# A change to a kernel

A Trainium2 kernel in raw Bass. Each change is traced through the code before it is run; then its result is given, and at the end why.

## The inputs

From the reference program:

~~~python
D_MODEL = 1024
BATCH = 1
SEQ = 512
DEPTH = 2
DEC_BATCH = 8
DEC_SEQ = 16
PAST_LEN = 256
CHUNK = 64
N_EVEN = (DEPTH + 1) // 2
N_ODD = DEPTH // 2
RMS_EPS = 1e-6
LN_EPS = 1e-5
CONF_DIM = 512
CONF_WIDTH = 31
SSD_HEADS = 8
SSD_HEAD_DIM = 64
SSD_DIM = SSD_HEADS * SSD_HEAD_DIM
SSD_STATE = 128
SSD_GROUPS = 2
SSD_CONV = 4
SSD_XBC = SSD_DIM + 2 * SSD_GROUPS * SSD_STATE
SSD_CHUNK = CHUNK
EV_PROJ = 2 * CONF_DIM + SSD_DIM + SSD_XBC + SSD_HEADS
EV_MIX = CONF_DIM + SSD_DIM
SC_DIM = 512
SC_WIDTH = 3
FOX_HEADS = 8
FOX_HEAD_DIM = 64
FOX_DIM = FOX_HEADS * FOX_HEAD_DIM
Q_BLOCK = 128
OD_PROJ = 3 * SC_DIM + 3 * FOX_DIM + FOX_HEADS
OD_MIX = SC_DIM + FOX_DIM
MEM_TOKENS = 256
MEM_HEADS = 4
MEM_HEAD_DIM = 128
MEM_DIM = MEM_HEADS * MEM_HEAD_DIM
FFN_DIM = -(-8 * D_MODEL // (3 * 256)) * 256
kernel_name = 'hybrid_stream_encoder_step'
~~~

The reference program's inputs, by name, type and shape:

~~~text
x_prompt: float32 [1, 512, 1024]
x_sample: float32 [8, 16, 1024]
state_conf_conv: float32 [1, 8, 30, 512]
state_ssd_conv: float32 [1, 8, 3, 1024]
state_ssd: float32 [1, 8, 8, 64, 128]
state_sconv: float32 [1, 8, 2, 512]
cache_fox_k: float32 [1, 8, 256, 8, 64]
cache_fox_v: float32 [1, 8, 256, 8, 64]
cache_fox_logf: float32 [1, 8, 256, 8]
cache_mem_k: float32 [2, 8, 256, 4, 128]
cache_mem_v: float32 [2, 8, 256, 4, 128]
mem_prompt: float32 [1, 256, 1024]
norm_mix_g: float32 [2, 1024]
norm_cross_g: float32 [2, 1024]
norm_mem_g: float32 [2, 1024]
norm_ffn_g: float32 [2, 1024]
ev_w_in: float32 [1, 1024, 2568]
ev_w_out: float32 [1, 1024, 1024]
conf_dw_w: float32 [1, 31, 512]
conf_dw_b: float32 [1, 512]
conf_ln_g: float32 [1, 512]
conf_ln_b: float32 [1, 512]
ssd_conv_w: float32 [1, 4, 1024]
ssd_conv_b: float32 [1, 1024]
ssd_dt_bias: float32 [1, 8]
ssd_a_log: float32 [1, 8]
ssd_d: float32 [1, 8]
ssd_norm_g: float32 [1, 512]
od_w_in: float32 [1, 1024, 3080]
od_w_out: float32 [1, 1024, 1024]
sconv_w: float32 [1, 3, 512]
fox_q_norm_g: float32 [1, 64]
fox_k_norm_g: float32 [1, 64]
fox_f_bias: float32 [1, 8]
xa_wq: float32 [2, 1024, 512]
xa_wk: float32 [2, 1024, 512]
xa_wv: float32 [2, 1024, 512]
xa_wo: float32 [2, 512, 1024]
xa_q_norm_g: float32 [2, 128]
xa_k_norm_g: float32 [2, 128]
ffn_w1: float32 [2, 1024, 2816]
ffn_w3: float32 [2, 1024, 2816]
ffn_w2: float32 [2, 2816, 1024]
~~~

## The kernel

This version passes the check below. Parts that the changes do not touch are left out, as marked.

~~~python
from contextlib import ExitStack
import numpy as np
import concourse.bass as bass
from concourse import mybir
F32 = mybir.dt.float32
F32R = mybir.dt.float32r
BF16 = mybir.dt.bfloat16
ALU = mybir.AluOpType
ACT = mybir.ActivationFunctionType
AX_X = mybir.AxisListType.X
P = 128
D = 1024
KD = D // P
SEQ, REQ, STEP = 512, 8, 16
NS = REQ * STEP
T = SEQ + NS
PAST = 256
HID = 2816
KH = HID // P
HALF = KH // 2
# ... lines 21 to 37 left out
RING = 4
WCH = 2048
# ... lines 40 to 64 left out
TILE0 = {k: v[0] for k, v in TILE.items() if k != "_"}
# ... lines 66 to 91 left out
CHUNKS, CHUNK, PIECE0 = [], {}, {"_": 0}
def _chunks(name, count, width, ends):
    CHUNK[name] = len(CHUNKS)
# ... lines 95 to 133 left out
FOX = [("prompt", j, qt) for j in range(NH // 2) for qt in reversed(range(4))]
# ... lines 135 to 149 left out
def build(nc, dram):
    ctx = ExitStack()
    with ctx:
        def sb(name, shape):
            return ctx.enter_context(nc.sbuf_tensor(name, shape, F32))
        def sem(name):
            return ctx.enter_context(nc.semaphore(name))
        const = sb("const", [P, CONST["_"]])
        par = sb("par", [P, PAR["_"]])
        def cst(name, rows=P):
            o, n = CONST[name]
            return const[0:rows, o:o + n]
        def cstb(name, rows=P):
# ... lines 163 to 167 left out
        with nc.sbuf_tensor("ring_split", [P, RING, WCH], F32R) as ring_r:
            pass
        ring = sb("ring", [P, RING, WCH])
        work = sb("work", [P, 4, T])
        sq = work[:, 0:2, :]
        with nc.sbuf_tensor("rstd_split", [P, 2, T], F32R) as rstd_r:
# ... lines 174 to 187 left out
        ARENA = 24064
        with nc.sbuf_tensor("front", [P, KD * T + ARENA], F32) as front:
            h = front[:, 0:KD * T].rearrange("p (k t) -> p k t", k=KD)
            arena = front[:, KD * T:]
        ODD = 2 * KD * T
        FQK_AT = ODD + 8 * T
        FV_AT = FQK_AT + 8 * T
        WS_AT = ODD + 2 * HALF * T
        END_AT = WS_AT + 4 * KD * P
# ... lines 197 to 201 left out
        def overlay(name, at, *shape):
            with ExitStack() as over:
                if at:
                    over.enter_context(nc.sbuf_tensor(name + "_room", [P, at], F32))
                return over.enter_context(nc.sbuf_tensor(name, [P, *shape], F32R))
        forget = overlay("forget", END_AT, SEQ)
# ... lines 208 to 214 left out
        with nc.sbuf_tensor("front_r", [P, KD * T + ARENA], F32R) as front_r:
            def split_rows(at, *shape):
                n = int(np.prod(shape))
                return front_r[:, KD * T + at:KD * T + at + n].rearrange("p (s k t) -> p s k t", s=shape[0], k=shape[1])
# ... lines 219 to 222 left out
        class Region:
            def __init__(self, at=0):
                self.at = at
            def __call__(self, *shape, rows=P):
                n = int(np.prod(shape))
                v = front[0:rows, KD * T + self.at:KD * T + self.at + n]
                self.at += n
                assert self.at <= ARENA, self.at
                names = "abcd"[:len(shape)]
                if len(shape) > 1:
                    v = v.rearrange(f"p ({' '.join(names)}) -> p {' '.join(names)}",
                                    **{c: s for c, s in zip(names[1:], shape[1:])})
                return v
# ... lines 236 to 238 left out
        scan_room = r.at
# ... lines 240 to 270 left out
        cgu = Region(r.at)(4, SC_ROW)
        r = Region(FQK_AT - KD * T)
        fqk = r(8, T)
        fv = r(NCH, 512)
        fl = r(T, rows=NH)
        f_parts = Region(FV_HI + 512 * KD - KD * T)(T)
        assert FV_HI + 512 * KD + T <= FV_AT
# ... lines 278 to 280 left out
        r = Region(-KD * T)
        kc = [r(2, 4, PAST)]
        vc = [r(2, 2, 512)]
        kc.append(r(2, 4, PAST))
        vc.append(r(2, 2, 512))
        fvr = r(2, 512, rows=STEP)
        qblk = r(REQ, 4, 2 * STEP)
        assert r.at <= ODD - KD * T
        finv = Region(END_AT + SEQ - KD * T)(REQ // 2, 2)
        r = Region()
        xq = [Region(at)(4, T) for at in (-KD * T, ODD - KD * T)]
        def caches(pair_at):
            return [(Region(at)(2, MH, MT), Region(at2)(2, 2, 512)) for at, at2 in pair_at]
# ... lines 294 to 315 stand in the diff
        fox_lo = [rstd_r, fox_low]
        def fv_low(s):
            return ring_r[:, (CHUNK["fv"] + s) % RING, :].rearrange("p (k n) -> p k n", k=KD)
        def fv_piece(i):
            half = slice(4 * (i % 2), 4 * (i % 2) + 4)
            src = ring[:, (CHUNK["fv"] + i // 2) % RING, :].rearrange("p (k n) -> p k n", k=KD)[:, half]
            return src, fv_hi[:, half, i // 2 * 256:(i // 2 + 1) * 256], fv_low(i // 2)[:, half]
        def odout_piece(i):
            at = (CHUNK["odout"] + i // 2) % RING
            src, lo = (w[:, at, :].rearrange("p (k n) -> p k n", k=KD)[:, :, i % 2 * P:(i % 2 + 1) * P]
                       for w in (ring, ring_r))
            return src, od_w[:, i % 2], lo
        wf = work[:, :, :].rearrange("p a b -> p (a b)")
        flog = wf[:, 2 * T:2 * T + REQ // 2 * KPAIR].rearrange("p (r t) -> p r t", r=REQ // 2)
        FLOG_ROWS = 64 + 32 + NH
# ... lines 331 to 335 left out
        assert 5 * 512 <= 4 * T
        G = [ctx.enter_context(nc.psum_tensor(f"G{i}", [P, 1024], F32)) for i in range(2)]
        S = ctx.enter_context(nc.psum_tensor("S", [P, 2, 512], F32))
        Q = ctx.enter_context(nc.psum_tensor("Q", [P, 2, 512], F32))
        QF = Q[:, :, :].rearrange("p a b -> p (a b)")
        HT = T // 2
        GF = [G[i][:, 512 - HT:512 + HT] for i in range(2)]
        fox_S = [S, G[0][:, :].rearrange("p (e m) -> p e m", e=2)]
        scan_X, scan_Y, scan_O, scan_S = G[0][:, 0:512], G[0][:, 512:1024], G[1][:, 0:512], G[1][:, 512:1024]
        scan_CB, scan_B, scan_E = Q[:, 0, 0:256], scan_X[:, 0:256], Q[:, 1, :]
        SF = S[:, :, :].rearrange("p a b -> p (a b)")[:, 512 - HT:512 + HT]
        def odout_out(i):
            return SF if i == 1 else GF[i % 2]
        assert TILE0["odout"] % 2 == 0
        fox_V = [G[1][:, 0:512], G[1][:, 512:1024]]
# ... lines 351 to 356 stand in the diff
            sem, ("ones_in", "const_in", "par_in", "mem_in", "pads_in"))
        x_in = [sem(f"x_in{i}") for i in range(KD // 2)]
        chunk_in = [sem(f"chunk_in{i}") for i in range(RING)]
        tile_done = sem("tile_done")
        read = [sem(f"read{i}") for i in range(2)]
        S_done, Q_done = sem("S_done"), sem("Q_done")
        S_read = [sem(f"S_read{i}") for i in range(2)]
        Q_read = [sem(f"Q_read{i}") for i in range(2)]
        act_self, dve_self = sem("act_self"), sem("dve_self")
        sq_ready, sq_used = sem("sq_ready"), sem("sq_used")
        added = sem("added")
        stat_read, rstd_ready = sem("stat_read"), sem("rstd_ready")
        applied = sem("applied")
        mk_applied, pool_self = sem("mk_applied"), sem("pool_self")
        small_ready, outs = sem("small_ready"), sem("outs")
        conv, xconv, xbc_done = sem("conv"), sem("xconv"), sem("xbc_done")
        mixed, conv_added, h_free, early_outs = map(sem, ("mixed", "conv_added", "h_free", "early_outs"))
        dt_abs, dt_log, cs_ready, de_ready = map(sem, ("dt_abs", "dt_log", "cs_ready", "de_ready"))
        state_in, gated, gn_squared, gn_added = map(sem, ("state_in", "gated", "gn_squared", "gn_added"))
        scan_x, scan_b, scan_l, scan_e, scan_y, scan_s, scan_run = map(
            sem, ("scan_x", "scan_b", "scan_l", "scan_e", "scan_y", "scan_s", "scan_run"))
        btok_ready, lm_ready, ee_ready, run_off = map(sem, ("btok_ready", "lm_ready", "ee_ready", "run_off"))
        xdt_ready, xdte_ready, pm_ready, y_read, state_ready = map(
            sem, ("xdt_ready", "xdte_ready", "pm_ready", "y_read", "state_ready"))
        skip_ready, crun_ready, run_decayed, run_state, run_added = map(
            sem, ("skip_ready", "crun_ready", "run_decayed", "run_state", "run_added"))
        forget_ready, run_zero, run_ready = map(
            sem, ("forget_ready", "run_zero", "run_ready"))
        fox_done, fox_neg, fox_exp, fox_norm = map(sem, ("fox_done", "fox_neg", "fox_exp", "fox_norm"))
        turn_done, turn_read, value_done, value_read = map(
            sem, ("turn_done", "turn_read", "value_done", "value_read"))
        neg_ready, prob_ready, qblk_ready = map(sem, ("neg_ready", "prob_ready", "qblk_ready"))
        keys_in = [sem(f"keys_in{i}") for i in range(2)]
        values_in = [sem(f"values_in{i}") for i in range(2)]
        xcache_in = [sem(f"xcache_in{i}") for i in range(4)]
        sc_out = sem("sc_out")
        sc_in, flog_in, f_abs, f_log, f_ready, gbc = map(
            sem, ("sc_in", "flog_in", "f_abs", "f_log", "f_ready", "gbc"))
# ... lines 395 to 398 left out
        def tile_wait(eng, n):
            eng.wait_ge(tile_done, n + 1)
# ... lines 401 to 406 left out
        def piece(name, u, s):
            up = name[0] != "d"
            rows = KD if up else HALF
            w = ring[:, (CHUNK[name] + u) % RING, 0:rows * (256 if up else P)].rearrange("p (k n) -> p k n", k=rows)
            src = w[:, :, s * P:(s + 1) * P] if up else w[:, s * KS:HALF if s else KS]
            KT = src.shape[1]
# ... lines 413 to 423 left out
        def _(sp):
# ... lines 425 to 427 left out
            def load(c, idx, free):
                array, _, width, _ = CHUNKS[c]
# ... lines 430 to 432 left out
                sp.dma_start(ring[:, c % RING, 0:width], dram[array][idx].rearrange("a p n -> (a p) n"))\
                    .then_inc(chunk_in[c % RING], 16)
# ... lines 435 to 444 left out
            def short_conv_states():
                sp.wait_ge(sc_in, 16 * 4)
                for j in range(4):
                    read_wait(sp, TILE0["cgu"] + 2 * j + 1)
                    sp.dma_start(dram["o_sc_p"][:, j], cgu[:, j, SEQ:SEQ + SW - 1]).then_inc(sc_out, 16)
# ... lines 450 to 472 left out
        def _(pool):
# ... lines 474 to 532 left out
            def low_part(q):
                pool.wait_ge(high, PIECE0["cgu"] + q + 1)
                name, u, s = PIECES1[q]
                src, hi, lo = piece(name, u, s)
# ... lines 537 to 596 left out
        def _(pe):
            nsq, nready, nstat = [0], [0], [0]
            nS, nQ = [0, 0], [0, 0]
            def mm(out, lhsT, rhs, start, stop, **kw):
                return nc.tensor.matmul(out, lhsT, rhs, start=start, stop=stop, **kw)
# ... lines 602 to 604 left out
            def begin(n, before=None):
                pe.wait_ge(read[n % 2], n // 2 if before is None else before)
                return G[n % 2]
# ... lines 608 to 621 left out
            def split_product(n, slot, p, KT, rhs, weights="up", before=None, normed=None, start=0, stop=True):
# ... lines 623 to 626 left out
                for k in range(KT):
                    if normed is not None:
                        pe.wait_ge(applied, normed + k)
                    for wpart, xpart in ((0, 0), (0, 1), (1, 0)):
                        w = split_weights(weights, slot, wpart)[:, k * P:(k + 1) * P]
                        for f in range(2):
                            fr = slice(f * HT, (f + 1) * HT)
# ... lines 634 to 637 left out
            def rows(buf):
                return lambda k: buf[:, k, :]
# ... lines 640 to 662 left out
            def projections(name, tiles, KT, rhs, cols=256, after=None, norm=None):
                normed = APPLIED[norm] - KD + 1 if norm else None
                for n in range(tiles):
                    if n % 2 == 0:
                        s = chunk(CHUNK[name] + n // 2)
                    project(TILE0[name] + n, s, n % 2 * P, KT, rhs, cols=cols, normed=None if n else normed)
                    if after:
                        after(n)
# ... lines 671 to 675 left out
            def narrow(n, wname, rows_of):
                out = begin(n)
                pe.wait_ge(par_in if wname == "wdt" else wf_ready, 16 if wname == "wdt" else 1)
                for k in range(KD):
                    q, o = k % 4, PAR[wname][0] + k * NH
                    rows, w = slice(32 * q, 32 * q + 32), par[:, o:o + 32]
# ... lines 682 to 747 left out
            def scan_ahead(c):
                fr = slice(c * P, (c + 1) * P)
# ... lines 750 to 777 left out
            def scan_outputs(c):
                fr, b = slice(c * P, (c + 1) * P), c % 2
# ... lines 780 to 820 left out
            def run_states(step):
# ... lines 822 to 825 left out
                for gr in range(2):
                    for i in range(2):
                        rows = slice(64 * (step // 2) + 32 * i, 64 * (step // 2) + 32 * i + 32)
# ... lines 829 to 869 left out
            for i in range(2):
                evout_part(i, range(6, KD)).then_inc(tile_done, 1)
# ... lines 872 to 877 left out
            def cross_and_ffn(l):
# ... lines 879 to 888 left out
                def scores(it):
# ... lines 890 to 895 left out
                    for sl in range(2):
                        o = S[:, b, sl * MT:(sl + 1) * MT]
                        if it < 8:
                            qt, hh = cross_item(it)
# ... lines 900 to 921 left out
                def values(it):
                    b = it % 2
                    out = begin(TILE0[f"xo{l}"] + it)
                    pe.wait_ge(Q_read[b], nQ[b])
                    for sl in range(2):
                        if it < 8:
                            hh = cross_item(it)[1] + sl
                            for kh in range(2):
                                m = mm(out[:, sl * P:(sl + 1) * P], mv[:, l, kh, hh * P:(hh + 1) * P],
                                       xPT[:, b, 2 * sl + kh, :], kh == 0, kh == 1)
                            continue
                        pair = 2 * (it - 8) + sl
                        for kh in range(2):
                            for e, hp in QUARTERS:
                                at = 64 * e + 32 * hp
                                m = mm(out[at:at + 32, sl * MT:(sl + 1) * MT], xPT[:, b, 2 * sl + kh, at:at + 32],
                                       xcache[l][pair][1][:, e, kh, hp * MT:(hp + 1) * MT], kh == 0, kh == 1,
# ... lines 939 to 945 stand in the diff
                            at = (2 * sl + odd) * P
                            m = nc.tensor.transpose(out[:, at:at + P], xov[l][:, it % 2, sl, odd * P:(odd + 1) * P], ident)
                    m.then_inc(tile_done, 1)
                scores(0)
                scores(1)
                query_stat(3)
                for it in range(2, NX + 3):
                    if it < NX:
                        scores(it)
                    if 2 <= it <= NX + 1:
# ... lines 956 to 966 stand in the diff
                    for j in range(2):
                        split_product(t0 + j, j, p0 + j, KD, hs, normed=first if j == 0 else None)
                        if half == "a" and j == 0:
                            pe.wait_ge(added, ADDED0[f"wo{l}"] + KD - 1)
                            nready[0] += KD
                            stat(0, 1, ones, src=rstd[:, nstat[0] % 2, :])
                    with pe.Fori(1, HALF) as i:
                        for j in range(2):
                            split_product(t0 + j, j, i * 2 + (p0 + j), KD, hs, before=i + (t0 + j) // 2)
                    t0, p0 = TILE0[f"down{l}{half}"], PIECE0[f"down{l}{half}"]
                    read_wait(pe, t0 - 2 * HALF + 2 * KS - 1)
                    def down(j, i=0, before=None):
                        n, p = t0 + j, i * 4 + (p0 + 2 * j)
                        split_product(n, 0, p, KS, gs, before=before, stop=False)
                        read_wait(pe, t0 - 1)
                        split_product(n, 1, p + 1, HALF - KS, gs, start=KS)
                    with pe.Fori(0, KD // 2) as i:
                        for j in range(2):
                            down(j, i, before=i + (t0 + j) // 2)
# ... lines 986 to 995 left out
            def frame_major_split(n, c):
# ... lines 997 to 1005 left out
                m.then_inc(tile_done, 1)
            t0, p0 = TILE0["cgu"], PIECE0["cgu"]
# ... lines 1008 to 1018 left out
            t0, p0 = TILE0["gb"], PIECE0["gb"]
# ... lines 1020 to 1026 left out
            t0, p0 = TILE0["fqk"], PIECE0["fqk"]
# ... lines 1028 to 1031 left out
            def fox_scores(it):
                kind, j, qt = FOX[it]
# ... lines 1034 to 1036 left out
                if kind == "prompt":
                    fr = slice(qt * P, (qt + 1) * P)
# ... lines 1039 to 1046 left out
                    for e in range(2):
                        fs, hh = slice(64 * e, 64 * e + 32 + NH), NH + 2 * j + e
                        mm(slot[:, e, 0:w], hot[fs, hh:hh + 1].broadcast_to([32 + NH, P]), forget[fs, 0:w],
                           False, False, skip_group_check=True)
                    for e in range(2):
                        fs, hh = slice(64 * e, 64 * e + 32 + NH), 2 * j + e
# ... lines 1053 to 1093 left out
            def fox_values(it):
                kind, j, qt = FOX[it]
# ... lines 1096 to 1098 left out
                if kind == "prompt":
                    for k in range(qt + 1):
                        for e in range(2):
                            hh = 2 * j + e
# ... lines 1103 to 1122 left out
            def odout_tile(i, ks):
# ... lines 1124 to 1127 left out
                _, w_hi, w_lo = odout_piece(i)
                for k in ks:
                    for part, (w, rhs) in enumerate(((w_hi, od_hi), (w_hi, od_lo), (w_lo, od_hi))):
                        for f in range(2):
                            fr = slice(f * HT, (f + 1) * HT)
# ... lines 1133 to 1160 left out
        def _(act):
            nsq, nsum, nstat, nself = [0], [0], [0], [0]
            def A(*a, **k):
                return nc.scalar.activation(*a, **k)
            def own(ins):
                ins.then_inc(act_self, 1)
                nself[0] += 1
                act.wait_ge(act_self, nself[0])
# ... lines 1169 to 1211 left out
            def high_part(name, u, s, done, count, i=0):
                c = CHUNK[name] + u
                if s == 0:
                    act.wait_ge(chunk_in[c % RING], i * 16 + 16 * (c // RING + 1))
                act.wait_ge(done, count)
                src, hi, _ = piece(name, u, s)
                A(hi, src, ACT.Copy).then_inc(high, 1)
# ... lines 1219 to 1239 left out
            t0 = TILE0["glu"]
            for j in range(4):
                if j >= 2:
                    read_wait(act, t0 + 2 * (j - 2) + 1)
# ... lines 1244 to 1248 left out
            def xbc_rows(j):
# ... lines 1250 to 1253 left out
                A(b, runs(G[n % 2][:, SEQ:T]), ACT.Copy).then_inc(read[n % 2], 1)
# ... lines 1255 to 1269 left out
            A(r, QF[:, 0:T], ACT.Copy).then_inc(stat_read, 1)
            act.wait_ge(stat_read, nstat[0])
            A(r, r, ACT.Copy, scale=1.0 / CONF).then_inc(rstd_ready, 1)
# ... lines 1273 to 1306 left out
            def chunk_squares(c):
                fr = slice(c * P, (c + 1) * P)
                act.wait_ge(gated, c + 1)
                A(work[:, :, fr], h[:, 4:8, fr], ACT.Square).then_inc(gn_squared, 1)
            for c in range(NCH):
# ... lines 1312 to 1322 left out
                if c < RUN:
                    if c >= 2:
                        act.wait_ge(scan_s, c - 1)
                    A(btok[c % 2], scan_B, ACT.Copy).then_inc(btok_ready, 1)
# ... lines 1327 to 1330 left out
                if c == 1:
                    act.wait_ge(scan_s, 1)
                    A(hT, scan_S, ACT.Copy).then_inc(state_ready, 1)
                    act.wait_ge(scan_run, 1)
                    A(yrun, scan_O, ACT.Copy).then_inc(run_off, 1)
# ... lines 1336 to 1340 left out
            def cross_and_ffn(l):
                act.wait_ge(outs, 16 * (ODD_OUTS if l else SCAN_OUTS))
                first = NX * l
                def exps(it):
                    b, i = it % 2, first + it
                    act.wait_ge(neg_ready, i + 1)
                    if i >= 3:
                        act.wait_ge(Q_done, i - 2)
                    for sl in range(2):
                        m = A(xP[:, it % 3, sl, :], S[:, b, sl * MT:(sl + 1) * MT], ACT.Exp, scale=SCALE_X,
                              bias=stats[:, b, 2 + sl:3 + sl], accum_out=stats[:, b, 4 + sl:5 + sl])
                    m.then_inc(S_read[b], 1)
                def turned(it):
                    b, i = it % 2, first + it
                    act.wait_ge(Q_done, i + 1)
                    if it >= 2:
# ... lines 1357 to 1365 stand in the diff
                        exps(it)
                    if it >= 2:
# ... lines 1368 to 1373 stand in the diff
                residual_squares(f"wo{l}", ffn_rows)
                inv_std(1, 1.0 / D)
                def gate(j, n, step=0):
                    act.wait_ge(read[n % 2], step * RING + n // 2 + 1)
                    A(tmp[:, j % 2, :], tmp[:, j % 2, :], ACT.Silu).then_inc(silu, 1)
                for half in "ab":
                    up, down = f"up{l}{half}", f"down{l}{half}"
                    t0 = TILE0[up]
                    def tiles(u, i=0):
                        for s in range(2):
                            n = t0 + 2 * u + s
                            nxt = (up, u + 1) if u < HALF - 1 else (down, 0)
                            high_part(*nxt, s, tile_done, i * (2 * RING) + n + 1, i)
                            if s == 0:
                                gate(u, n, i)
                    with act.Fori(0, HALF // RING) as i:
                        for u in range(RING):
                            tiles(u, i)
                    for u in range(HALF // RING * RING, HALF):
# ... lines 1393 to 1425 left out
            def fv_high(i):
                c = CHUNK["fv"] + i // 2
                act.wait_ge(chunk_in[c % RING], 16 * (c // RING + 1))
                src, hi, _ = fv_piece(i)
                A(hi, src, ACT.Copy).then_inc(fv_high_done, 1)
            t0 = TILE0["cgu"]
            for j in range(4):
                if j >= 2:
                    read_wait(act, t0 + 2 * (j - 2) + 1)
# ... lines 1435 to 1442 left out
            for c in range(NCH):
# ... lines 1444 to 1447 left out
                A(fv[:, c, :], G[n % 2][:, 0:512], ACT.Copy, scale=rtok[:, c:c + 1]).then_inc(read[n % 2], 1)
# ... lines 1449 to 1455 left out
            def fqk_splits(j):
                high_part1(14 + j)
                if 1 <= j <= 4:
                    read_wait(act, TILE0["gb"] + j - 1)
                    A(od_hi[j - 1], cacc[:, j - 1, :], ACT.Copy).then_inc(od_rows_hi, 1)
            head_norms(lambda j: fqk[:, FQK[j], :], TILE0["fqk"], 8, 1.0 / HD, out=GF,
                       after=fqk_splits, eps=5)
# ... lines 1463 to 1471 left out
            def fox_turned(it):
# ... lines 1473 to 1479 left out
                A(fPT[:, b, :, 0:w], Q[:, :, 0:w], ACT.Copy).then_inc(turn_read, 1)
            def odout_high(i):
# ... lines 1482 to 1487 left out
                act.wait_ge(chunk_in[c % RING], 16 * (c // RING + 1))
                src, hi, _ = odout_piece(i)
                A(hi, src, ACT.Copy).then_inc(od_high, 1)
# ... lines 1491 to 1506 left out
        def _(dve):
            v = nc.vector
            nself, nnorm, nadd = [0], [0], [0]
            def own(ins):
                ins.then_inc(dve_self, 1)
                nself[0] += 1
                dve.wait_ge(dve_self, nself[0])
# ... lines 1514 to 1522 left out
            def add_residual(name, after=None, total=None, out=G, special={}):
                for j in range(KD):
                    n = TILE0[name] + j
                    tile_wait(dve, n)
                    src = special.get(j, out[n % 2][:, 0:T])
                    v.tensor_tensor(x[:, j, :], x[:, j, :], src, ALU.add)\
                        .then_inc(read[n % 2], 1)
                    add_square(name, j, total=total)
                    if after:
                        after(j)
                add_square(name, KD, total=total)
# ... lines 1534 to 1552 left out
            def low_part(name, u, s, i=0):
                dve.wait_ge(high, i * (2 * RING) + (PIECE0[name] + 2 * u + s + 1))
                src, hi, lo = piece(name, u, s)
# ... lines 1556 to 1601 left out
            def conv_taps(count):
                for at in range(taps_done[0], taps_done[0] + count):
# ... lines 1604 to 1609 left out
                    else:
                        dve.wait_ge(conv, at - 1)
                        ins = v.scalar_tensor_tensor(out=out, in0=src, scalar=tap, in1=out,
# ... lines 1613 to 1640 left out
            def decay_sums():
# ... lines 1642 to 1664 left out
                for at, w, s0, ns in ((0, P, 0, 4), (SEQ, STEP, 4, REQ)):
                    seg = lambda row: dtb[:, row, at:at + w * ns].rearrange("p (s t) -> p s t", s=ns)
                    ins = v.tensor_tensor(seg(2), seg(3), csend[:, s0:s0 + ns].unsqueeze(2).broadcast_to([NH, ns, w]),
# ... lines 1668 to 1670 left out
            for j in range(KD):
# ... lines 1672 to 1680 left out
                for w in range(XW):
                    for i in range(2):
# ... lines 1683 to 1685 left out
                        else:
                            dve.wait_ge(xconv, done - 1)
                            ins = v.scalar_tensor_tensor(out=out[i], in0=src, scalar=pr("xw", j * XW + w),
# ... lines 1689 to 1702 left out
            def scan_inputs(c):
# ... lines 1704 to 1711 left out
                for gr in range(2):
                    dve.wait_ge(lm_ready, 2 * c + gr + 1)
                    ins = v.tensor_tensor(Pm[b][:, 4 * gr:4 * gr + 4, :], Lm[:, 4 * gr:4 * gr + 4, :],
# ... lines 1715 to 1717 left out
            def scan_results(c):
                fr, b = slice(c * P, (c + 1) * P), c % 2
# ... lines 1720 to 1724 left out
                if c == 0:
                    v.tensor_tensor(h[:, 4:8, fr], four(scan_Y), zs[:, :, fr], ALU.mult).then_inc(gated, 1)
# ... lines 1727 to 1735 left out
                v.tensor_tensor(h[:, 4:8, fr], ysc, zs[:, :, fr], ALU.mult).then_inc(gated, 1)
# ... lines 1737 to 1757 left out
            def cross_and_ffn(l):
# ... lines 1759 to 1761 left out
                def request_queries():
                    dve.wait_ge(applied, APPLIED[f"q{l}.3"])
                    for hh in range(MH):
                        at = hh % 2 * 32
                        ins = v.tensor_copy(xqb[l][:, :, hh // 2, at:at + STEP], runs(xq[l][:, hh, SEQ:T]))
                    ins.then_inc(qblk_ready, 1)
                def maxima(it):
                    b, i = it % 2, first + it
                    dve.wait_ge(S_done, i + 1)
                    own(v.tensor_reduce(stats[:, b, 0:2], S[:, b, :].rearrange("p (s m) -> p s m", s=2),
# ... lines 1772 to 1774 left out
                def normalise(it):
# ... lines 1776 to 1778 left out
                    if it >= 8:
                        total.then_inc(prob_ready, 1)
                        return
                    own(total)
                    v.tensor_tensor(xP[:, it % 3, :, :], xP[:, it % 3, :, :],
                                    stats[:, b, 6:8].unsqueeze(2).broadcast_to([P, 2, MT]), ALU.mult)\
                        .then_inc(prob_ready, 1)
                def results(it):
                    n = TILE0[f"xo{l}"] + it
                    tile_wait(dve, n)
# ... lines 1789 to 1796 stand in the diff
                        ins = v.tensor_tensor(xov[l][:, b, :, :], o[:, 0:512].rearrange("p (s d) -> p s d", s=2),
                                              stats[:, b, 6:8].unsqueeze(2).broadcast_to([P, 2, MT]), ALU.mult)
                    ins.then_inc(read[n % 2], 1)
# ... lines 1800 to 1812 stand in the diff
                    dve.wait_ge(sq_ready, at + 1)
                    if j == 0:
                        dve.wait_ge(added, nadd[0])
                    v.scalar_tensor_tensor(out=sq[:, at % 2, :], in0=tmp[:, 0, :], scalar=1e-6 * P / D,
                                           in1=sq[:, at % 2, :], op0=ALU.mult, op1=ALU.add).then_inc(q_eps, 1)
# ... lines 1818 to 1823 stand in the diff
                    add_eps(j + 1)
# ... lines 1825 to 1830 stand in the diff
                for it in range(2, NX + 3):
                    if it < NX:
                        maxima(it)
                    if it <= NX:
                        normalise(it - 1)
                    if it == 4:
                        request_queries()
                    if it >= 3:
                        results(it - 3)
                for it in range(8, NX):
# ... lines 1841 to 1850 stand in the diff
                gf = gs[:, :, :, :].rearrange("p a k t -> p a (k t)")
                def scaled_tile(j, n, step=0):
                    dve.wait_ge(read[(n + 1) % 2], step * RING + (n - 3) // 2 + 1)
                    dve.wait_ge(tile_done, step * (2 * RING) + n + 1)
                    v.tensor_tensor(tmp[:, j % 2, :], GF[n % 2], ffn_std, ALU.mult).then_inc(read[n % 2], 1)
                def gated_tile(j, n, silus, step=0):
                    at = bass.ds(step * (RING * T) + j * T, T)
                    raw, hi, lo = tmp[:, j % 2, :], gf[:, 0, at], gf[:, 1, at]
                    own = step * (3 * RING) + (nself[0] + 3 * j)
                    dve.wait_ge(silu, step * RING + (silus + j + 1))
                    dve.wait_ge(tile_done, step * (2 * RING) + n + 2)
                    v.tensor_tensor(raw, raw, GF[(n + 1) % 2], ALU.mult).then_inc(dve_self, 1)
                    dve.wait_ge(dve_self, own + 1)
                    v.tensor_tensor(raw, raw, ffn_std, ALU.mult).then_inc(dve_self, 1)
                    dve.wait_ge(dve_self, own + 2)
                    v.tensor_copy(hi, raw).then_inc(dve_self, 1)
                    dve.wait_ge(dve_self, own + 3)
                    v.tensor_tensor(lo, raw, hi.bitcast(F32), ALU.subtract).then_inc(read[(n + 1) % 2], 1)
                dve.wait_ge(rstd_ready, m + 1)
                for half in "ab":
                    up, down = f"up{l}{half}", f"down{l}{half}"
                    t0 = TILE0[up]
                    def tiles(u, i=0):
                        nxt = (up, u + 1) if u < HALF - 1 else (down, 0)
# ... lines 1875 to 1884 left out
                    for j in range(KD):
# ... lines 1886 to 1891 left out
                        v.tensor_tensor(x[:, j, :], x[:, j, :], GF[n % 2], ALU.add).then_inc(read[n % 2], 1)
# ... lines 1893 to 1899 left out
            def run_state_sums(step):
                g = 4 * (step // 2) + step % 2
                rows = h0T[:, g:g + 3:2, :]
                dve.wait_ge(run_state, step + 1)
                dve.wait_ge(run_decayed, 1)
                v.tensor_tensor(rows, rows, S[:, :, :], ALU.add).then_inc(run_added, 1)
# ... lines 1906 to 1923 left out
            def fv_low_part(i):
                dve.wait_ge(fv_high_done, i + 1)
                src, hi, lo = fv_piece(i)
                v.tensor_tensor(lo, src, hi.bitcast(F32), ALU.subtract).then_inc(fv_split, 1)
            def forget_sums():
                n = TILE0["f"]
                tile_wait(dve, n)
                v.tensor_tensor(fl, G[n % 2][0:NH, 0:T], odd_std[0:NH], ALU.mult).then_inc(read[n % 2], 1)
# ... lines 1932 to 1944 left out
                for at in (32, 96):
                    ins = v.tensor_tensor(forget[at:at + NH, :], fcp, forget[0:NH, :].bitcast(F32), ALU.subtract)
                ins.then_inc(forget_ready, 1)
            taps = [0]
            def short_conv(j):
                dve.wait_ge(sc_in, 16 * 4)
                read_wait(dve, TILE0["cgu"] + 2 * j + 1)
                for w in range(SW):
                    for i in range(2):
# ... lines 1954 to 1957 left out
                        else:
                            dve.wait_ge(gbc, taps[0] - 1)
                            ins = v.scalar_tensor_tensor(out=out, in0=src, scalar=pr("sw", j * SW + w), in1=out,
# ... lines 1961 to 1982 left out
            for j in range(4):
                ins = v.tensor_tensor(cacc[:, j, :], cacc[:, j, :], odd_std, ALU.mult)
            own(ins)
            forget_sums()
            for j in range(4):
                n = TILE0["gb"] + j
                tile_wait(dve, n)
                v.tensor_tensor(cacc[:, j, :], cacc[:, j, :], GF[n % 2], ALU.mult).then_inc(read[n % 2], 1)
# ... lines 1991 to 2006 left out
            def request_low(e):
                lo = slice(64 * e + 32, 64 * e + 32 + NH)
                own(v.tensor_tensor(run_forget[lo, :, :], flog[64 * e:64 * e + NH, :, :],
                                    run_forget[64 * e:64 * e + NH, :, :].bitcast(F32), ALU.subtract))
            def request_queries():
                rows = slice(0, FLOG_ROWS)
# ... lines 2013 to 2046 left out
            def fox_normalise(it):
                b, w = it % 2, fox_width(it)
                kind, p, _ = FOX[it]
# ... lines 2050 to 2057 left out
            def fox_results(it):
                kind, j, qt = FOX[it]
# ... lines 2060 to 2062 left out
                if kind == "prompt":
                    fr = slice(qt * P, (qt + 1) * P)
                    own(v.tensor_copy(fox_hi[:, j, fr], out[:, 0:P]))
                    ins = v.tensor_tensor(fox_lo[j // 2][:, j % 2, fr], out[:, 0:P], fox_hi[:, j, fr].bitcast(F32),
                                          ALU.subtract)
                else:
                    dve.wait_ge(fox_norm, it + 1)
                    ins = v.tensor_tensor(fov[:, j % 2, :, :], out[:, 0:2 * P].rearrange("p (i d) -> p i d", i=2),
                                          finv[:, j, :].unsqueeze(2).broadcast_to([P, 2, P]), ALU.mult)
                ins.then_inc(value_read, 1)
            def fox_run_results(it):
# ... lines 2074 to 2084 left out
                for e in range(2):
                    half = slice(64 * e, 64 * e + 64)
                    for a in range(2):
                        ins = v.tensor_tensor(new_rows(fox_lo[a][half]), srcs[e][:, 2 * a:2 * a + 2],
                                              new_rows(fox_hi[half])[:, 2 * a:2 * a + 2].bitcast(F32), ALU.subtract)
                ins.then_inc(value_read, 1)
            def odout_low(i):
                dve.wait_ge(od_high, i + 1)
                src, hi, lo = odout_piece(i)
# ... lines 2094 to 2264 left out
~~~

## The check

Each version is built for the chip and then run in the instruction-level simulator with its race detector on. The run must end, and the outputs must be finite and agree with the reference within bounds. A version can fail by a data race, a semaphore race, a deadlock, NaN or inf, wrong values, a read of memory that it has not written, or a refusal by the build. The simulator fills memory that was never written with NaN and refuses most reads of bytes that still belong to an earlier tile.

## Change 1, to the kernel above

~~~diff
--- before.py
+++ after.py
@@ -294,22 +294,26 @@
         CACHE = 2 * MH * MT
         odd_at = ODD - KD * T
         wq_at = [ARENA - 4 * KD * P, odd_at + 12 * T]
-        xqb_at = [4 * CACHE, wq_at[1] + 4 * KD * P + 2 * CACHE]
+        xqb_at = [4 * CACHE, wq_at[1] + 8 * T + 2 * CACHE]
         xo_at = [scan_room, wq_at[1]]
-        xov_at = [scan_room + 4 * T + 4 * CACHE, xo_at[1] + 4 * T]
-        more = scan_room + 4 * T
+        more = scan_room + 8 * T
+        xov_at = [-1024, wq_at[1] - 1024]
+        pair1 = xo_at[1] + 8 * T
         xcache = [caches([(0, 2 * CACHE), (CACHE, 3 * CACHE), (more, more + 2 * CACHE), (more + CACHE, more + 3 * CACHE)]),
                   caches([(odd_at + 4 * T, odd_at + 4 * T + CACHE),
-                          (wq_at[1] + 4 * KD * P, wq_at[1] + 4 * KD * P + CACHE), (-KD * T, CACHE - KD * T),
+                          (pair1, pair1 + CACHE), (-KD * T, CACHE - KD * T),
                           (2 * CACHE - KD * T, 3 * CACHE - KD * T)])]
         hq = [split_rows(scan_room, 2, KD, T), hs]
         wq = [split_rows(at, 2, 2, KD * P) for at in wq_at]
         xqb = [Region(at)(REQ, 2, 48) for at in xqb_at]
-        xo = [Region(at)(4, T) for at in xo_at]
+        xo = [split_rows(at, 2, 4, T) for at in xo_at]
         xov = [Region(at)(2, 2, 256) for at in xov_at]
         assert 4 * CACHE + REQ * 96 <= scan_room and wq_at[0] >= scan_room + 2 * KD * T
-        assert odd_at + 4 * T + 2 * CACHE <= wq_at[1] and xqb_at[1] + REQ * 96 <= ARENA
-        assert xov_at[1] + 1024 <= wq_at[1] + 4 * KD * P
+        assert odd_at + 4 * T + 2 * CACHE <= xov_at[1] and pair1 >= wq_at[1] + 4 * KD * P and more + 4 * CACHE <= END_AT - KD * T and xqb_at[1] + REQ * 96 <= ARENA
+        assert all(ODD - KD * T <= at and at + 8 * T <= ODD - KD * T + 2 * HALF * T for at in xo_at)
+        def wo_chunk(l, i):
+            at = (CHUNK[f"wo{l}"] + i) % RING
+            return ring[:, at, 0:1024], ring_r[:, at, 1024:2048], ring_r[:, at, 0:1024]
         od_hi = [od_rows_r[:, (4 + k) * T:(5 + k) * T] for k in range(4)] + [fox_hi[:, j, :] for j in range(4)]
         od_lo = [od_rows_r[:, k * T:(k + 1) * T] for k in range(4)] + [rstd_r[:, i, :] for i in range(2)] \
             + [fox_low[:, i, :] for i in range(2)]
@@ -351,6 +355,7 @@
         high, split = sem("high"), sem("split")
         od_rows_hi, od_rows, od_high, od_split = map(sem, ("od_rows_hi", "od_rows", "od_high", "od_split"))
         half_used = sem("half_used")
+        wo_high, wo_split = sem("wo_high"), sem("wo_split")
         rtok_done, fv_high_done, fv_split, wf_ready = map(sem, ("rtok_done", "fv_high_done", "fv_split", "wf_ready"))
         h_hi, q_eps, silu = map(sem, ("h_hi", "q_eps", "silu"))
         ones_in, const_in, par_in, mem_in, pads_in = map(
@@ -939,7 +944,7 @@
                                        tile_position=(0, at))
                     m.then_inc(tile_done, 1)
                 def run_turns(it):
-                    out = begin(TILE0[f"xt{l}"] + it - 8)
+                    out = begin(TILE0[f"xt{l}"] + it - 8)[:, 512:1024]
                     read_wait(pe, TILE0[f"xo{l}"] + it)
                     for sl in range(2):
                         for odd in range(2):
@@ -956,11 +961,26 @@
                         transposes(it - 2)
                     if it >= 3:
                         values(it - 3)
+                def output_half(n, f):
+                    out = GF[(TILE0[f"wo{l}"] + n) % 2]
+                    pe.wait_ge(wo_split, 4 * l + n // 2 + 1)
+                    _, hi, lo = wo_chunk(l, n // 2)
+                    fr = slice(f * HT, (f + 1) * HT)
+                    for k in range(4):
+                        at = k * 256 + n % 2 * P
+                        for i, (w, xpart) in enumerate(((hi, 0), (hi, 1), (lo, 0))):
+                            m = mm(out[:, fr], w[:, at:at + P], xo[l][:, xpart, k, fr], k + i == 0, k + i == 5)
+                    return m
                 for it in range(8, NX):
                     run_turns(it)
+                    output_half(it - 8, 0)
                 read_wait(pe, TILE0[f"xt{l}"])
                 read_wait(pe, TILE0[f"xt{l}"] + 1)
-                projections(f"wo{l}", 8, 4, rows(xo[l]))
+                for n in range(8):
+                    if n >= 2:
+                        begin(TILE0[f"wo{l}"] + n)
+                        output_half(n, 0)
+                    output_half(n, 1).then_inc(tile_done, 1)
                 for half in "ab":
                     t0, p0 = TILE0[f"up{l}{half}"], PIECE0[f"up{l}{half}"]
                     first = APPLIED[f"ffn{l}"] - KD + 1 if half == "a" else None
@@ -1357,9 +1377,20 @@
                         tile_wait(act, TILE0[f"xo{l}"] + it - 2)
                     A(xPT[:, b, :, :].rearrange("p a b -> p (a b)"), Q[:, b, :], ACT.Copy)\
                         .then_inc(Q_read[b], 1)
+                def output_high(i):
+                    c = CHUNK[f"wo{l}"] + i
+                    act.wait_ge(chunk_in[c % RING], 16 * (c // RING + 1))
+                    src, hi, _ = wo_chunk(l, i)
+                    A(hi, src, ACT.Copy).then_inc(wo_high, 1)
+                def beside_head(j):
+                    if j < 2:
+                        high_part(f"q{l}", 1, j, tile_done, t0 + j + 1)
+                    if j == 2:
+                        output_high(0)
+                        output_high(1)
                 t0 = TILE0[f"q{l}"]
                 head_norms(lambda j: xq[l][:, j, :], t0, 4, 1.0 / P, eps=5, out=GF,
-                           after=lambda j: j < 2 and high_part(f"q{l}", 1, j, tile_done, t0 + j + 1),
+                           after=beside_head,
                            last=lambda: exps(0))
                 for it in range(1, NX + 2):
                     if it < NX:
@@ -1368,6 +1399,8 @@
                         turned(it - 2)
                 def ffn_rows(j):
                     high_row(hs, j, f"ffn{l}")
+                    if j < 2:
+                        output_high(2 + j)
                     if j == 5:
                         for s in range(2):
                             high_part(f"up{l}a", 0, s, tile_done, TILE0[f"wo{l}"] + 1)
@@ -1789,8 +1822,10 @@
                     o = G[n % 2]
                     if it < 8:
                         qt, hh = cross_item(it)
-                        ins = v.tensor_copy(xo[l][:, hh:hh + 2, qt * P:(qt + 1) * P],
-                                            o[:, 0:2 * P].rearrange("p (s q) -> p s q", s=2))
+                        hi, lo = (xo[l][:, part, hh:hh + 2, qt * P:(qt + 1) * P] for part in range(2))
+                        o = o[:, 0:2 * P].rearrange("p (s q) -> p s q", s=2)
+                        own(v.tensor_copy(hi, o))
+                        ins = v.tensor_tensor(lo, o, hi.bitcast(F32), ALU.subtract)
                     else:
                         b = it % 2
                         dve.wait_ge(prob_ready, first + it + 1)
@@ -1800,13 +1835,21 @@
                 def run_results(it):
                     n = TILE0[f"xt{l}"] + it - 8
                     tile_wait(dve, n)
-                    for sl in range(2):
-                        at = SEQ + (2 * (it - 8) + sl) * 2 * STEP
-                        for odd in range(2):
-                            src = G[n % 2][:, (2 * sl + odd) * P:(2 * sl + odd + 1) * P]\
-                                .rearrange("p (e g c) -> p e g c", e=2, g=2)[:, :, :, odd * STEP:(odd + 1) * STEP]
-                            ins = v.tensor_copy(xo[l][:, odd::2, at:at + 2 * STEP]
-                                                .rearrange("p g (e t) -> p e g t", e=2), src)
+                    for part in range(2):
+                        for sl in range(2):
+                            at = SEQ + (2 * (it - 8) + sl) * 2 * STEP
+                            for odd in range(2):
+                                o = 512 + (2 * sl + odd) * P
+                                src = G[n % 2][:, o:o + P]\
+                                    .rearrange("p (e g c) -> p e g c", e=2, g=2)[:, :, :, odd * STEP:(odd + 1) * STEP]
+                                hi, lo = (xo[l][:, i, odd::2, at:at + 2 * STEP].rearrange("p g (e t) -> p e g t", e=2)
+                                          for i in range(2))
+                                if part == 0:
+                                    ins = v.tensor_copy(hi, src)
+                                else:
+                                    ins = v.tensor_tensor(lo, src, hi.bitcast(F32), ALU.subtract)
+                        if part == 0:
+                            own(ins)
                     ins.then_inc(read[n % 2], 1)
                 def add_eps(j):
                     at = SQUARE0[f"q{l}"] + j
@@ -1818,6 +1861,10 @@
                 add_eps(0)
                 for s in range(2):
                     low_part(f"q{l}", 1, s)
+                def output_low(i):
+                    dve.wait_ge(wo_high, 4 * l + i + 1)
+                    src, hi, lo = wo_chunk(l, i)
+                    v.tensor_tensor(lo, src, hi.bitcast(F32), ALU.subtract).then_inc(wo_split, 1)
                 def query_norm(j):
                     norm([(xq[l][:, j, :],) * 2], lambda _: pr(f"xq{l}"))
                 for j in range(3):
@@ -1825,6 +1872,9 @@
                     if j == 2:
                         maxima(0)
                     query_norm(j)
+                    if j == 1:
+                        output_low(0)
+                        output_low(1)
                 maxima(1)
                 normalise(0)
                 query_norm(3)
@@ -1841,10 +1891,12 @@
                     run_results(it)
                 def ffn_rows(j):
                     low_row(hs, j, f"ffn{l}", 3 * KD * l + KD)
+                    if j < 2:
+                        output_low(2 + j)
                     if j == 5:
                         for s in range(2):
                             low_part(f"up{l}a", 0, s)
-                add_residual(f"wo{l}", ffn_rows)
+                add_residual(f"wo{l}", ffn_rows, out=GF)
                 m = nnorm[0]
                 ffn_std = rstd[:, m % 2, :]
                 nnorm[0] += 1
~~~

### Trace

1. The hunks in order.
- Layout: `more`, `xov_at`, `xqb_at[1]` and pair 1 of layer 1 move. `xo` becomes a two-part F32R buffer of 8*T. `wo_chunk` takes src, hi and lo from one ring slot.
- Semaphores: `wo_high` and `wo_split` are added.
- PE: `run_turns` moves to columns 512:1024. `output_half` replaces `projections` for wo, and half 0 of tiles 0 and 1 is issued after `run_turns(8)` and `run_turns(9)` respectively.
- ACT: `output_high(0)` and `(1)` follow head 2; `(2)` and `(3)` sit in `ffn_rows`.
- DVE: `results` and `run_results` write hi and lo. `output_low` is added, and the wo residual reads `GF`.

2. Layout numbers. T=640, KD*T=5120, odd_at=5120, CACHE=2048, ARENA=24064 and `wq_at=[19968, 12800]`. The kept assert bounds `scan_room` from 8960 to 9728. Then `more+4*CACHE` = scan_room+13312, at most 23040, while END_AT-KD*T = 28416-5120 = 23296. `xo_at[0]+5120` is at most 14848 and `xo_at[1]+5120` is 17920, both under 5120+14080=19200. The new asserts hold.

3. Layer 1 by address: xq 5120..7680, pair 0 7680..11776, xov 11776..12800, xo 12800..17920, pair 1 17920..22016, xqb 22016..22784. The assert 5120+2560+4096 <= 11776 holds with equality. Pairs 2 and 3 occupy -5120..3072. No live overlap appears. xo lies over wq[1] (12800..16896), but its first write waits for an xo tile, issued after all q tiles. The Trainium skill says that MATMULs complete in program order.

4. Layer 0: xq -5120..-2560, xov -1024..0, pairs 0 and 1 0..8192, xqb 8192..8960, xo scan_room..+5120, pairs 2 and 3 from +5120 to +13312. Is the tail of pair 3 over wq[0] at 19968 harmful? Pairs 2 and 3 already lie inside `hq[0]` (scan_room..+10240), so a correct load has to follow the last q0 tile. That moment also frees wq[0]. The load's own wait is left out. xov[0] lies in old h rows, and its write comes at item 8, long after the mix projection.

5. Is xqb[1] at 22016 cleared safely? Its clearing and the buffers of the odd phase there are in left-out lines. The old place 20992 and the new one are both inside the split-weight range, arena 19200..23296. Nothing printed shows a conflict; this stays a residual risk.

6. Ring slot. The removed call used KT=4 and cols=256, so a chunk is 1024 wide in a slot of 2048. hi goes to 1024:2048, and lo overwrites src element for element. Could an older user still read the upper half? `output_high` waits `chunk_in`, and the load of that slot already had to follow the old user. The address `k*256 + n % 2 * P` ends at 3*256+128+128=1024.

7. Counts. ACT raises `wo_high` for i=0,1,2,3 per layer. DVE waits 4*l+i+1 and raises `wo_split`; PE waits 4*l+n//2+1. For l=1, n=7 that is 8, and the total is 8.

8. Can the early waits close a cycle? DVE calls `output_low(0)` after `query_norm(1)`, so it needs ACT's `after(2)`. The square of head 2 reuses a sq buffer that needs `add_eps(0)`, issued by DVE before the loop; `add_eps(2)` is in iteration 1 before `query_norm(1)`. No ACT step up to `after(2)` is seen to need `query_norm(2)`. ACT then waits for wo chunks 0 and 1. The ring holds q0, q1, wo0 and wo1 together, so their loads need only the stage before q. Whether SP puts a cache load with a later wait ahead of them is left out.

9. Later chunks: tile 4 needs `wo_split` 3. That comes from `ffn_rows(0)` on DVE, after the residual of tile 0 and ACT's `output_high(2)`. wo2 reuses q0's slot, free since q. Tile 6 needs `ffn_rows(1)`, after tile 1. PE delivers tiles 0 to 3 on splits 1 and 2 alone, with `begin` for tiles 2 and 3 needing residuals 0 and 1, which precede each corresponding `ffn_rows`. There is no cycle.

10. PSUM. `GF` is columns 192:832, so half 0 is 192..511 in bank 0 and half 1 is 512..831 in bank 1. xt has two tiles, so wo tile 0 has the parity of xt tile 0. DVE reads the turns in bank 1 while PE writes half 0 in bank 0. Could PE clear live data? The Trainium skill says that a start clears written bits over its own 2 KiB bank only; each half is a complete group. `k + i == 0` holds once, and `k + i == 5` only at k=3, i=2.

11. Bank 0 beforehand: does DVE still read item 8 or 9 there? `begin` of the xt tile and `read_wait(... xo + it)` cover item 8 before half 0 of tile 0 and item 9 before that of tile 1. Half 1 of both follows `read_wait` on xt and xt+1. For n>=2 `begin` covers both banks.

12. Is xo complete when half 0 reads frames 0..319? All four heads are needed, which items 0..2 and 4..6 write for these frames. `values(8)` waited for the read of xo tile 6 and `values(9)` for tile 7, both before `run_turns(8)`. Each such increment sits on the lo write, and the hi write went through `own`. Frames 320..639 include request frames 512..639, written by `run_results` before its read increment. The same waits cover them before half 1.

13. DVE operands: `tensor_tensor(lo, src, hi.bitcast(F32))` has one PSUM input, which is legal. The request view is [P, e=2, g=2, 16], three free dims on every side, and the Trainium skill gives `s3s3d3_tt` three 3-D patterns. The source offset 512+(2*sl+odd)*128 matches PE's shifted output. `own(ins)` between the parts orders hi before lo, and `gated_tile` takes `nself[0]` afterwards, so its base follows the added increments.

14. tile_done: eight wo increments, on half 1 only, after both xt increments. Half 0 carries none, and half 1 is issued later in order, so both are complete. `add_residual(..., out=GF)` reads exactly 192..831.

15. Reuse after wo. hs is written by `ffn_rows` from the residual of tile 0 while PE still reads xo. hs must be -5120..5120, since xq[1] starts at 5120. xo[0] starts at 8960 or later and xo[1] at 12800. gs overlays xo but is written only after an up tile, hence after wo. The next load into a wo slot, which covers the hi half too, follows the tiles of that chunk.

16. Weighing: no printed line yields a fault. The riskiest new access is half 0 written beside DVE's read of the turns; `begin(...)[:, 512:1024]` with the 192..511 span of `GF` closes it. What remains is hidden: the clearing of xqb[1] at its new address, cache load waits, and SP order before wo0 and wo1. The forecast is a pass.

Verdict before the run: it passes the check (chance of passing: 77 in 100).

### Result

The version passed the check. It also gave the right result on a Trainium2 chip.

## Why change 1 passed

A near version failed with a data race:

~~~text
RaceCondition: Single-core race (core 0)
WRITE(front) without proper synchronization with prior op WRITE(forget) which is Pool instruction #71, but this WRITE is only synchronized with Pool instructions through #41.
Prior Instruction I-486 :  PL Memset out=[dt.float32@forget_set:[[512, 128], [1, 512]]] mode=Const constant=0  update:S[run_zero]++1
Current Instruction I-9369 : DVE TensorTensor wait:S[prob_ready]>=10 out=[dt.float32@front_set+27920:[[29184, 128], [1, 512]]] in=[dt.float32@G0_set:[[1024, 128], [1, 512]], dt.float32@stats_set+14:[[16, 128], [1, 2], [0, 256]]] op=AluOpType.mult  update:S[read0]++1
~~~

From that version to this one:

~~~diff
--- before.py
+++ after.py
@@ -298,5 +298,5 @@
         xo_at = [scan_room, wq_at[1]]
         more = scan_room + 8 * T
-        xov_at = [more + 4 * CACHE, wq_at[1] - 1024]
+        xov_at = [-1024, wq_at[1] - 1024]
         pair1 = xo_at[1] + 8 * T
         xcache = [caches([(0, 2 * CACHE), (CACHE, 3 * CACHE), (more, more + 2 * CACHE), (more + CACHE, more + 3 * CACHE)]),
@@ -310,5 +310,5 @@
         xov = [Region(at)(2, 2, 256) for at in xov_at]
         assert 4 * CACHE + REQ * 96 <= scan_room and wq_at[0] >= scan_room + 2 * KD * T
-        assert odd_at + 4 * T + 2 * CACHE <= xov_at[1] and pair1 >= wq_at[1] + 4 * KD * P and xov_at[0] + 1024 <= ARENA and xqb_at[1] + REQ * 96 <= ARENA
+        assert odd_at + 4 * T + 2 * CACHE <= xov_at[1] and pair1 >= wq_at[1] + 4 * KD * P and more + 4 * CACHE <= END_AT - KD * T and xqb_at[1] + REQ * 96 <= ARENA
         assert all(ODD - KD * T <= at and at + 8 * T <= ODD - KD * T + 2 * HALF * T for at in xo_at)
         def wo_chunk(l, i):
@@ -1897,5 +1897,5 @@
                         for s in range(2):
                             low_part(f"up{l}a", 0, s)
-                add_residual(f"wo{l}", ffn_rows)
+                add_residual(f"wo{l}", ffn_rows, out=GF)
                 m = nnorm[0]
                 ffn_std = rstd[:, m % 2, :]
~~~

The tight spot is where layer 0's `xov` goes once `xo` doubles to `8 * T`. The near version had `xov_at = [more + 4 * CACHE, ...]`. The message gives an item 9 write: `prob_ready` >= 10, and `stats_set+14` is `stats[:, 1, 6:8]`. So 27920 is the second 512-column half, `xov[0]` starts at front column 27408 (arena 22288), and `scan_room` is 8976.

`forget` is overlaid at `END_AT` = 28416 and spans 28416..28928. The write covers 27920..28432, so 16 columns fall into bytes that Pool's memset wrote. The message shows DVE synchronized with Pool only through #41, while the memset is #71.

The rule comes from the message: two writes to the same bytes by different engines need synchronization. The overlay comes from the code.

The line `xov_at = [-1024, wq_at[1] - 1024]` moves the buffer to front 4096..5120, far from `forget`. The new assert checks the remaining tail: `more + 4 * CACHE` = 22288 <= 23296. The near assert allowed `xov_at[0] + 1024` = 23312 because it compared with `ARENA` = 24064, not with `forget`'s start. In the kernel before the change, `xov[0]` ended at arena 20752, which protected it.

The trace in hindsight. The forecast was right. Steps 2 and 4 decided the real risk: step 2 puts pair 3's end below 23296, and step 4 places `xov[0]` at -1024..0. Neither names `forget` as what begins at 23296.

Step 4 is false in "Pairs 2 and 3 already lie inside `hq[0]` (scan_room..+10240)": they run from +5120 to +13312 now, and ran from +2560 to +10752 before. They overlap `hq[0]` and extend past it.

Steps 4, 5, 8, 9 and 15 rest partly on left-out lines: cache load waits, clearing of `xqb[1]`, load and slot order, and the place of `hs`. The pass settles these doubts for the simulator, and the correct chip result shows no harm in that run.

To carry over. When an enlarged buffer pushes its neighbours up a hand-laid arena, compare each new end with the start of every overlay in it, here `forget` at `END_AT`, and not only with the arena's size.
